# Reordering the index-query projection around the index-key duplication on the tensor engine, with new PSUM banks for two of its tiles

A Trainium2 kernel in raw Bass, reviewed for correctness before it was run.

## The reference

~~~python
import math
import jax, jax.numpy as jnp
from jax import lax
import numpy as np
D_MODEL = 1024
BATCH = 1
SEQ = 512
DEPTH = 2
N_MIXERS = 2
N_HEADS = 16
A_LATENT = 128
A_VHEAD = 64
IDX_HEADS = 8
IDX_DIM = 64
TOPK_MAX = 256
Q_BLOCK = 128
B_KV_HEADS = 2
B_HEAD_DIM = 64
WINDOW = 128
D_FF = ((8 * D_MODEL + 3 * 256 - 1) // (3 * 256)) * 256
REL_BUCKETS = 32
REL_MAX_DIST = 128
EPS = 1e-6
A_SIZES = [N_HEADS * A_LATENT, A_LATENT, IDX_HEADS * IDX_DIM, IDX_DIM, IDX_HEADS]
A_IN = sum(A_SIZES)
B_SIZES = [N_HEADS * B_HEAD_DIM, B_KV_HEADS * B_HEAD_DIM, B_KV_HEADS * B_HEAD_DIM]
B_IN = sum(B_SIZES)
N_A_LAYERS = (DEPTH + 1) // 2
N_B_LAYERS = DEPTH // 2
kernel_name = "hybrid_dsa_swa_sink_t5bias_swiglu"
def _split(proj, sizes):
    offs, o = [], 0
    for s in sizes[:-1]:
        o += s
        offs.append(o)
    return jnp.split(proj, offs, axis=-1)
def rms_norm(x, g):
    xf = x.astype(jnp.float32)
    y = xf * lax.rsqrt(jnp.mean(xf * xf, axis=-1, keepdims=True) + EPS)
    return (y * g.astype(jnp.float32)).astype(x.dtype)
def rel_bucket(rel):
    n = jnp.maximum(rel, 0)
    max_exact = REL_BUCKETS // 2
    nf = jnp.maximum(n, max_exact).astype(jnp.float32)
    large = max_exact + (jnp.log(nf / max_exact) / math.log(REL_MAX_DIST / max_exact)
                         * (REL_BUCKETS - max_exact)).astype(jnp.int32)
    large = jnp.minimum(large, REL_BUCKETS - 1)
    return jnp.where(n < max_exact, n, large)
def dsa_mixer(h, w_in, latent_g, w_uv, w_out, rel_bias):
    B, T, _ = h.shape
    H, R = N_HEADS, A_LATENT
    k_sel = min(TOPK_MAX, T // 4)
    nblk = T // Q_BLOCK
    q_lat, c_kv, q_idx, k_idx, w_idx = _split(h @ w_in, A_SIZES)
    q_lat = q_lat.reshape(B, T, H, R)
    q_idx = q_idx.reshape(B, T, IDX_HEADS, IDX_DIM)
    c_kv = rms_norm(c_kv, latent_g)
    w_idx = w_idx * (IDX_HEADS ** -0.5)
    def to_blocks(a):
        return jnp.moveaxis(a.reshape((B, nblk, Q_BLOCK) + a.shape[2:]), 1, 0)
    s_pos = jnp.arange(T)
    def block(args):
        i, qlb, qib, wib = args
        t_pos = i * Q_BLOCK + jnp.arange(Q_BLOCK)
        dots = jnp.einsum('bqjd,bsd->bqjs', qib, k_idx) * (IDX_DIM ** -0.5)
        score = jnp.einsum('bqj,bqjs->bqs', wib, jax.nn.relu(dots)).astype(jnp.float32)
        causal = s_pos[None, :] <= t_pos[:, None]
        score = jnp.where(causal[None], score, -jnp.inf)
        _, idx = lax.top_k(score, k_sel)
        valid = idx <= t_pos[None, :, None]
        kv = jax.vmap(lambda c, ix: c[ix])(c_kv, idx)
        logits = jnp.einsum('bqhr,bqkr->bhqk', qlb, kv).astype(jnp.float32) * (R ** -0.5)
        bias = rel_bias[rel_bucket(t_pos[None, :, None] - idx)]
        logits = logits + jnp.transpose(bias, (0, 3, 1, 2)).astype(jnp.float32)
        logits = jnp.where(valid[:, None], logits, -jnp.inf)
        p = jax.nn.softmax(logits, axis=-1).astype(kv.dtype)
        return jnp.einsum('bhqk,bqkr->bqhr', p, kv)
    o = lax.map(block, (jnp.arange(nblk), to_blocks(q_lat), to_blocks(q_idx), to_blocks(w_idx)))
    o = jnp.moveaxis(o, 0, 1).reshape(B, T, H, R)
    o = jnp.einsum('bthr,hrd->bthd', o, w_uv).reshape(B, T, H * A_VHEAD)
    return o @ w_out
def swa_mixer(h, w_in, b_in, sinks, w_out, b_out, rel_bias):
    B, T, _ = h.shape
    W, G, KV, Dh = WINDOW, N_HEADS // B_KV_HEADS, B_KV_HEADS, B_HEAD_DIM
    nb = T // W
    q, k, v = _split(h @ w_in + b_in, B_SIZES)
    q = q.reshape(B, nb, W, KV, G, Dh)
    k = k.reshape(B, nb, W, KV, Dh)
    v = v.reshape(B, nb, W, KV, Dh)
    def with_prev(a):
        prev = jnp.pad(a, ((0, 0), (1, 0), (0, 0), (0, 0), (0, 0)))[:, :-1]
        return jnp.concatenate([prev, a], axis=2)
    kk, vv = with_prev(k), with_prev(v)
    logits = jnp.einsum('bnqkgd,bnskd->bnkgqs', q, kk).astype(jnp.float32) * (Dh ** -0.5)
    rel = (W + jnp.arange(W))[:, None] - jnp.arange(2 * W)[None, :]
    in_win = (rel >= 0) & (rel < W)
    key_exists = (jnp.arange(nb)[:, None] * W + jnp.arange(2 * W)[None, :] - W) >= 0
    mask = in_win[None] & key_exists[:, None, :]
    bias = rel_bias[rel_bucket(rel)].reshape(W, 2 * W, KV, G)
    logits = logits + jnp.transpose(bias, (2, 3, 0, 1)).astype(jnp.float32)
    logits = jnp.where(mask[None, :, None, None], logits, -jnp.inf)
    sink = jnp.broadcast_to(sinks.reshape(KV, G)[None, None, :, :, None, None].astype(jnp.float32),
                            logits.shape[:-1] + (1,))
    p = jax.nn.softmax(jnp.concatenate([logits, sink], axis=-1), axis=-1)[..., :-1]
    o = jnp.einsum('bnkgqs,bnskd->bnqkgd', p.astype(vv.dtype), vv)
    return o.reshape(B, T, N_HEADS * Dh) @ w_out + b_out
def swiglu(h, w_gate_up, w_down):
    g, u = jnp.split(h @ w_gate_up, 2, axis=-1)
    return (jax.nn.silu(g) * u) @ w_down
def setup_inputs(seed: int = 0) -> dict:
    key = jax.random.key(seed)
    ks = jax.random.split(key, 20)
    f = jnp.float32
    def w(k, shape, fan_in):
        return jax.random.normal(k, shape, f) * (fan_in ** -0.5)
    def gain(k, shape):
        return 1.0 + 0.02 * jax.random.normal(k, shape, f)
    return {
        "x": jax.random.normal(ks[0], (BATCH, SEQ, D_MODEL), f),
        "rel_bias": 0.5 * jax.random.normal(ks[1], (REL_BUCKETS, N_HEADS), f),
        "attn_norm": gain(ks[2], (DEPTH, D_MODEL)),
        "ffn_norm": gain(ks[3], (DEPTH, D_MODEL)),
        "final_norm": gain(ks[4], (D_MODEL,)),
        "a_w_in": w(ks[5], (N_A_LAYERS, D_MODEL, A_IN), D_MODEL),
        "a_latent_norm": gain(ks[6], (N_A_LAYERS, A_LATENT)),
        "a_w_uv": w(ks[7], (N_A_LAYERS, N_HEADS, A_LATENT, A_VHEAD), A_LATENT),
        "a_w_out": w(ks[8], (N_A_LAYERS, N_HEADS * A_VHEAD, D_MODEL), N_HEADS * A_VHEAD),
        "b_w_in": w(ks[9], (N_B_LAYERS, D_MODEL, B_IN), D_MODEL),
        "b_b_in": 0.02 * jax.random.normal(ks[10], (N_B_LAYERS, B_IN), f),
        "b_sinks": 0.5 * jax.random.normal(ks[11], (N_B_LAYERS, N_HEADS), f),
        "b_w_out": w(ks[12], (N_B_LAYERS, N_HEADS * B_HEAD_DIM, D_MODEL), N_HEADS * B_HEAD_DIM),
        "b_b_out": 0.02 * jax.random.normal(ks[13], (N_B_LAYERS, D_MODEL), f),
        "ffn_w_gate_up": w(ks[14], (DEPTH, D_MODEL, 2 * D_FF), D_MODEL),
        "ffn_w_down": w(ks[15], (DEPTH, D_FF, D_MODEL), D_FF),
    }
def reference(x, rel_bias, attn_norm, ffn_norm, final_norm,
              a_w_in, a_latent_norm, a_w_uv, a_w_out,
              b_w_in, b_b_in, b_sinks, b_w_out, b_b_out,
              ffn_w_gate_up, ffn_w_down):
    for layer in range(DEPTH):
        j = layer // N_MIXERS
        h = rms_norm(x, attn_norm[layer])
        if layer % N_MIXERS == 0:
            x = x + dsa_mixer(h, a_w_in[j], a_latent_norm[j], a_w_uv[j], a_w_out[j], rel_bias)
        else:
            x = x + swa_mixer(h, b_w_in[j], b_b_in[j], b_sinks[j], b_w_out[j], b_b_out[j], rel_bias)
        h = rms_norm(x, ffn_norm[layer])
        x = x + swiglu(h, ffn_w_gate_up[layer], ffn_w_down[layer])
    return rms_norm(x, final_norm)
_drawn_inputs = setup_inputs
def setup_inputs(seed=0):
    import zlib
    import numpy as np
    out = dict(_drawn_inputs(seed))
    spreads = {}
    factors = {'ffn_norm': 2.842,
     'final_norm': 8.289,
     'a_latent_norm': 6.796,
     'b_b_in': 21.914,
     'b_sinks': 31.51,
     'b_b_out': 18.451}
    for name, (base, spread) in spreads.items():
        noise = np.random.default_rng([zlib.crc32(name.encode()), seed]).standard_normal(out[name].shape)
        drawn = base * np.exp(spread * noise) if base else spread * noise
        out[name] = __import__('jax').numpy.asarray(drawn.astype(out[name].dtype))
    for name, factor in factors.items():
        out[name] = (out[name] * factor).astype(out[name].dtype)
    return out
~~~

## The kernel before

This version passed the check below.

Parts that the change does not touch are left out, as marked.

~~~python
from contextlib import ExitStack
import numpy as np
import concourse.bass as bass
from concourse import mybir
F32 = mybir.dt.float32
F32R = mybir.dt.float32r
ALU = mybir.AluOpType
ACT = mybir.ActivationFunctionType
P = 128
D = 1024
T = 512
DM = D // P
NB = T // P
FF = 2816
FT = FF // P
H = 16
R = 128
DH = 64
JI = 8
TOPK = 128
BUCKETS, MAX_DIST = 32, 128
EPS = 1e-6
BIG = 1e30
TAKEN = -3e38
A_CKV, A_QI, A_KI = H * R, H * R + R, H * R + R + JI * DH
OFF = [0, P, 3 * P, 6 * P]
CAUSAL = 10 * P
OFFB = [0, P, 3 * P, 5 * P]
WIN = 7 * P
C_ID, C_DUP, C_CAUSAL, C_HOT = 0, P, 2 * P, 3 * P
ROW_A, ROW_B = 640, 384
GLEN = ROW_A + ROW_B
C_END = C_HOT + GLEN
# ... lines 34 to 37 left out
SLOT = 2048
KD = FT // 2
CUT_WIDE, CUT_DOWN = (1024, 2048), (768, KD * P)
# ... lines 41 to 51 left out
SQ_BANK = (4, 5, 7)
B_OUT_BANK = (4, 1, 2, 3, 0, 1, 2, 3)
# ... lines 54 to 70 left out
def trunk(nc, x_in, rel_bias, par_in, a_w_in, a_w_uv, a_w_out, b_w_in, b_sinks, b_w_out,
          w_gate_up, w_down, consts, bias_row, bias_toep, out):
    ctx = ExitStack()
    with ctx:
        def sb(name, shape, dt=F32, where=ctx):
            return where.enter_context(nc.sbuf_tensor(name, shape, dt))
        def sem(name):
            return ctx.enter_context(nc.semaphore(name))
# ... lines 79 to 132 left out
        am.close()
        qi_hi, qi_lo = q_hi[:, 8:12, :], q_lo[:, 8:12, :]
        ki_hi, ki_lo = q_hi[:, 12, :], q_lo[:, 12, :]
        kw = prob0[:, 0:T]
# ... lines 137 to 182 left out
        ps = ctx.enter_context(nc.psum_tensor("ps", [P, 8, T], F32))
# ... lines 184 to 186 left out
        G_ATTN, G_FFN, G_FINAL, B_IN, B_OUT, G_LAT = (0, 8), (16, 24), 32, 40, 50, 58
        GAIN = [G_ATTN[0], G_FFN[0], G_ATTN[1], G_FFN[1]]
# ... lines 189 to 206 left out
        kw_done, ki_dup, ki_h, ki_l, w_tr, w_done = (sem(n) for n in
                                                     ("kw_done", "ki_dup", "ki_h", "ki_l", "w_tr", "w_done"))
        qi_h, qi_l = sem("qi_h"), sem("qi_l")
        dots, relu_done, acc_done, acc_zero = sem("dots"), sem("relu_done"), sem("acc_done"), sem("acc_zero")
        craw_done, csq_done, css_sum, cstd_done, crstd_done, cn_done = (
# ... lines 212 to 242 left out
        TAB = 16
# ... lines 244 to 457 left out
                    b_normalise(k, a)
                if k in (1, 3, 5):
                    split_lo(S_BQ + 3 + k // 2)
            for n in range(S_BO + 2, S_F1 + 2):
                split_lo(n)
            feed_forward(S_F1, S_D1)
        @block.tensor
        def _(pe):
            def mm3(dst, wh, wl, xh, xl, start, stop, **kw):
                nc.tensor.matmul(dst, wh, xh, start=start, stop=False, **kw)
                nc.tensor.matmul(dst, wh, xl, start=False, stop=False, **kw)
                return nc.tensor.matmul(dst, wl, xh, start=False, stop=stop, **kw)
            def mm3_two(dst, wh, wl, xh, xl):
                for w, x, first, end in ((wh, xh, True, False), (wh, xl, False, False), (wl, xh, False, True)):
                    for u in range(2):
                        last = nc.tensor.matmul(dst[u], w[u], x[u], start=first, stop=end)
                return last
            def tile(dst, n, it, col, ncol, rhs_hi, rhs_lo, k0=0, nk=DM, start=True, stop=True):
                second = 0 if S_BQ <= n < S_BO else (CUT_DOWN if nk == KD else CUT_WIDE)[0] // ncol
                for k in range(nk):
                    if col == 0 and k in (0, second):
                        pe.wait_ge(lo_done, 2 * n + 1 + (k >= second) + 4 * it)
                    c = k * ncol + col
                    last = mm3(dst, w_hi[:, n % 2, c:c + P], w_lo[:, n % 2, c:c + P],
                               rhs_hi(k0 + k), rhs_lo(k0 + k), start and k == 0, stop and k == nk - 1)
                last.then_inc(unit_done, 1)
            def first_tiles(dst, n, e, ks=range(DM)):
                for k in ks:
                    if k in (0, CUT_WIDE[0] // 256):
                        pe.wait_ge(lo_done, 2 * n + 1 + (k > 0))
                    pe.wait_ge(xlo_done, DM * e + k + 1)
                    for u in range(2):
                        c = k * 256 + u * P
                        last = mm3(dst[u], w_hi[:, n % 2, c:c + P], w_lo[:, n % 2, c:c + P],
                                   xh(k), xl(k), k == 0, k == DM - 1)
                        if k == DM - 1:
                            last.then_inc(unit_done, 1)
            def xh(k):
                return xs_hi[:, k * T:(k + 1) * T]
            def xl(k):
                return xs_lo[:, k * T:(k + 1) * T]
            def norm_sum(e):
                pe.wait_ge(ss_done, DM * (e + 1))
                nc.tensor.matmul(ps[:, 6, :], ones[:, :], ss[:, :], start=True, stop=True).then_inc(ss_sum, 1)
            def x_turn(half):
                pe.wait_ge(x_in_s[half], 16 * NB)
                for m in range(half * DM // 2, (half + 1) * DM // 2):
                    if m == 6:
                        pe.wait_ge(g_done, 2)
                    for t in range(NB):
                        last = nc.tensor.transpose(ps[:, m, t * P:(t + 1) * P],
                                                   x_tok[:, t, m * P:(m + 1) * P], ident)
                    last.then_inc(x_tr, 1)
            pe.wait_ge(id_in, 16)
            pe.wait_ge(small_in, 16)
            nc.tensor.transpose(ps[:, 7, 0:59], par_rows[:, :], ident[0:59, 0:59]).then_inc(par_t, 1)
            x_turn(0)
            pe.wait_ge(hot_in, 32)
            pe.wait_ge(rel_one, 1)
            pe.wait_ge(par_done, 1)
            nc.tensor.matmul(ps[0:H, 6, :], rel_sb[:, :], hot[:, 0:T], start=True, stop=True).then_inc(g_mm, 1)
            nc.tensor.matmul(ps[0:H, 7, 0:GLEN - T], rel_sb[:, :], hot[:, T:GLEN], start=True, stop=True).then_inc(g_mm, 1)
            x_turn(1)
            pe.wait_ge(x_new, 2)
            first_tiles((ps[:, 0, :], ps[:, 1, :]), 0, 0)
            pe.wait_ge(x_new, 4)
            tile(ps[:, 2, :], 1, 0, 0, 256, xh, xl)
            pe.wait_ge(set_up, 3)
            norm_sum(0)
            tile(ps[:, 3, :], 1, 0, P, 256, xh, xl)
            pe.wait_ge(kw_done, 2)
            pe.wait_ge(tab_in, TAB)
            nc.tensor.matmul(ps[:, 4, :], dup, kw[0:DH, :], start=True, stop=True).then_inc(ki_dup, 1)
            for i in range(1, NB):
                last = nc.tensor.transpose(ps[:, 7, i * JI:(i + 1) * JI], kw[DH:DH + JI, i * P:(i + 1) * P],
                                           ident[DH:DH + JI, DH:DH + JI])
            last.then_inc(w_tr, 1)
            pe.wait_ge(craw_done, 1)
            tile(ps[:, 0, :], 2, 0, 0, 256, xh, xl)
            tile(ps[:, 1, :], 2, 0, P, 256, xh, xl)
            pe.wait_ge(ki_l, 1)
            for i in range(1, NB):
                h = i - 1
                n = S_A2 + h // 2
                pe.wait_ge(qa_done, h + 1)
                pe.wait_ge(lo_done, 2 * n + 2)
                def dots_two(j):
                    d = h * JI + j
                    if d >= 4:
                        pe.wait_ge(relu_done, d - 2)
                    else:
                        pe.wait_ge(qi_l, d + 2)
                    r = (slice(0, DH), slice(DH, P))
                    n_keys = (i + 1) * P
                    mm3_two([ps[:, (d + u + 2) % 4, 0:n_keys] for u in range(2)],
                            [qi_hi[q, j // 2, i * P:(i + 1) * P] for q in r],
                            [qi_lo[q, j // 2, i * P:(i + 1) * P] for q in r],
                            [ki_hi[q, 0:n_keys] for q in r], [ki_lo[q, 0:n_keys] for q in r]).then_inc(dots, 2)
                def query(ks):
                    for k in ks:
                        c = k * 256 + (h % 2) * P
                        last = mm3(ps[:, 4 + h % 2, :], w_hi[:, n % 2, c:c + P], w_lo[:, n % 2, c:c + P],
                                   xh(k), xl(k), k == 0, k == DM - 1)
                    return last
                lead = 2 if i == 1 else 0
                if lead:
                    query(range(0, lead))
                dots_two(0)
                dots_two(2)
                query(range(lead, 4 + lead // 2))
                dots_two(4)
                dots_two(6)
                query(range(4 + lead // 2, DM)).then_inc(unit_done, 1)
            pe.wait_ge(csq_done, 1)
            nc.tensor.matmul(ps[:, 6, :], ones[:, :], sq[:, 0, :], start=True, stop=True).then_inc(css_sum, 1)
            pe.wait_ge(relu_done, 3 * JI)
            pe.wait_ge(qa_done, 4)
            tile(ps[:, 3, :], S_A2 + 1, 0, P, 256, xh, xl)
            def q_tile(v, i):
                pe.wait_ge(qa_done, 4 * i + v + 3)
                tile(ps[:, v, :], S_A2 + 2 + v // 2, i, (v % 2) * P, 256, xh, xl)
            with pe.Fori(0, 2) as i:
                for v in range(4):
                    q_tile(v, i)
            for v in range(3):
                q_tile(v, 2)
            def out_first(s0, hi, lo, done, ks, per=1):
                for k in ks:
                    pe.wait_ge(done, per * (k + 1))
                    pe.wait_ge(lo_done, 2 * s0 + 2)
                    for u in range(2):
                        c = k * 256 + u * P
                        last = mm3(ps[:, u, :], w_hi[:, s0 % 2, c:c + P], w_lo[:, s0 % 2, c:c + P],
                                   hi[:, k, :], lo[:, k, :], k == 0, k == DM - 1)
                        if k == DM - 1:
                            last.then_inc(unit_done, 1)
            def out_rest(s0, e, hi, lo, m0=2):
                for m in range(m0, DM):
                    if m >= 4:
                        pe.wait_ge(x_new, DM * e + m - 3)
                    tile(ps[:, m % 4, :], s0 + m // 2, 0, (m % 2) * P, 256,
                         lambda k: hi[:, k, :], lambda k: lo[:, k, :])
            def values(j):
                s, h0 = j % 4, 8 * (j // 4)
                if j == 0:
                    pe.wait_ge(cT_l, 1)
                    pe.wait_ge(uvl_done, 1)
                if j >= 4:
                    pe.wait_ge(av_l, j - 3)
                mm3(ps[:, 4 + s, :], cT_hi[:, s * P:(s + 1) * P], cT_lo[:, s * P:(s + 1) * P],
# ... lines 608 to 671 left out
            def feed_forward(layer, e, s_gu, s_d):
                def ff_tile(j, it=0):
                    for v in range(2):
                        if j >= 2:
                            pe.wait_ge((gate_done, up_done)[v], FT * layer + j - 1 + 2 * it)
                        tile(ps[:, 2 * (j % 2) + v, :], s_gu + j, it, v * P, 256, xh, xl)
                pe.wait_ge(x_new, DM * e + 6)
                first_tiles((ps[:, 0, :], ps[:, 1, :]), s_gu, e)
# ... lines 680 to 684 left out
                def down_tile(m, it):
                    pe.wait_ge(x_new, DM * (e + 1) + m - 1 + 2 * it)
                    for c in range(2):
                        pe.wait_ge(al_done, FT * layer + KD * (c + 1))
                        tile(ps[:, 4 + m % 2, :], s_d + 2 * m + c, 2 * it, 0, P,
                             lambda k: act_hi[:, k, :], lambda k: act_lo[:, k, :],
                             k0=c * KD, nk=KD, start=c == 0, stop=c == 1)
# ... lines 692 to 715 left out
            for u in range(2):
                tile(ps[:, 2 + u, :], S_BQ, 0, u * P, 256, xh, xl)
            pe.wait_ge(kvb_done, 2)
            for s in range(NB):
                last = nc.tensor.transpose(ps[:, 7, s * P:(s + 1) * P], kv[:, 1, s * P:(s + 1) * P], ident)
            last.then_inc(v_tr, 1)
            def b_project(u, ks):
# ... lines 723 to 726 left out
                for k in ks:
                    c = k * 256 + (u % 2) * P
                    last = mm3(ps[:, 4, :], w_hi[:, n % 2, c:c + P], w_lo[:, n % 2, c:c + P],
                               xh(k), xl(k), k == 0, k == DM - 1)
                if ks[-1] == DM - 1:
                    last.then_inc(unit_done, 1)
# ... lines 733 to 836 left out
            last.then_inc(ss_sum, 1)
        @block.scalar
        def _(act):
            def split_hi(n, it=0, after=0):
                for half in range(2):
                    split_half(n, half, it, after)
            def split_half(n, half, it=0, after=0):
                if half == 0 and n == 0:
                    act.wait_ge(raw_fore, 32)
                elif half == 0 or n == 0:
                    act.wait_ge(raw_full[n % 2], 32 * (n // 2 + 1) + 32 * it)
                    if n >= 2:
                        act.wait_ge(unit_done, after)
                nc.scalar.copy(pieces(w_hi, n)[half], pieces(raw, n)[half]).then_inc(hi_done, 1)
            def split_after(m, it=0):
                split_hi(m + 2, it, units_through(m) + (1 if is_down(m) else 2) * 2 * it)
            def new_x(e, m, par, gain=None):
                c = DM * e + m
                n0 = held(act, c + 1)
                n1 = held(act, c - 1)
                act.wait_ge(tab_in, TAB)
                act.wait_ge(x_new, n0)
                if gain is not None:
                    nc.scalar.activation(xs_hi_m(m), x[:, m, :], ACT.Copy,
                                         scale=params[:, bass.ds(gain + m, 1)]).then_inc(xhi_done, 1)
                if e > 0 or m >= 2:
                    act.wait_ge(tab_in, TAB)
                    act.wait_ge(ss_done, n1)
                nc.scalar.activation(sq[:, par, :], x[:, m, :], ACT.Square).then_inc(sq_done, 1)
            def xs_hi_m(m):
                return xs_hi[:, bass.ds(m * T, T)]
            def norm(e):
                act.wait_ge(ss_sum, e + 1)
                nc.scalar.activation(std[:, :], ps[:, 6, :], ACT.Sqrt, bias=eps[:, 0:1], scale=1.0 / D)\
                    .then_inc(std_done, 1)
            def load_table(func):
                nc.scalar.activation(spare[:, 0:1], eps[:, :], func)
            act.dma_start(par_rows[:, :], par_in).then_inc(small_in, 16)
            for half in range(2):
                c = slice(half * T, (half + 1) * T)
                for t in (1, 3):
                    act.dma_start(x_tok[:, t, c], x_in[0, t * P:(t + 1) * P, c]).then_inc(x_in_s[half], 16)
                if half == 0:
                    act.dma_start(hot[:, :], consts[0:BUCKETS + 1, C_HOT:C_END]).then_inc(hot_in, 16)
                    act.dma_start(rel_sb[0:BUCKETS, :], rel_bias).then_inc(hot_in, 16)
            act.wait_ge(set_up, 4)
            load_table(ACT.Sqrt)
            act.wait_ge(par_done, 1)
            for m in range(DM):
                act.wait_ge(x_tr, m + 1)
                nc.scalar.activation(xs_hi_m(m), ps[:, m, :], ACT.Copy,
                                     scale=params[:, GAIN[0] + m:GAIN[0] + m + 1]).then_inc(xhi_done, 1)
                if m in (1, 5):
                    split_half(0, m // 4)
            split_hi(1)
            for m in range(DM):
                act.wait_ge(x_new, DM if m < 3 else m + 1)
                if m >= 3:
                    act.wait_ge(ss_done, m - 2)
                nc.scalar.activation(ps[:, SQ_BANK[m % 3], :], x[:, m, :], ACT.Square).then_inc(sq_done, 1)
            split_after(0)
            norm(0)
            act.wait_ge(ki_dup, 1)
            nc.scalar.copy(ki_hi, ps[:, 4, :]).then_inc(ki_h, 1)
            for u in range(2):
                act.wait_ge(unit_done, u + 3)
                nc.scalar.copy(qi_hi[:, u, :], ps[:, 2 + u, :]).then_inc(qi_h, 1)
            split_after(1)
            for u in range(2):
                act.wait_ge(unit_done, u + 5)
                nc.scalar.copy(qi_hi[:, 2 + u, :], ps[:, u, :]).then_inc(qi_h, 1)
            split_after(2)
            def q_head(h):
                act.wait_ge(qa_done, h + 3)
                nc.scalar.copy(q_hi[:, h, :], q_new[h % 2]).then_inc(qh_done, 1)
            act.wait_ge(craw_done, 1)
            act.wait_ge(ss_done, DM)
            nc.scalar.activation(sq[:, 0, :], c_raw, ACT.Square).then_inc(csq_done, 1)
            for i in range(1, NB):
                for j in range(JI):
                    d = (i - 1) * JI + j
                    act.wait_ge(dots, d + 1)
                    if d >= 4:
                        act.wait_ge(acc_done, d - 3)
                    nc.scalar.activation(relu[:, d % 4, 0:(i + 1) * P], ps[:, (d + 2) % 4, 0:(i + 1) * P],
                                         ACT.Relu).then_inc(relu_done, 1)
                if i == 2:
                    split_after(S_A2)
                    q_head(0)
            q_head(1)
            act.wait_ge(css_sum, 1)
            nc.scalar.activation(std[:, :], ps[:, 6, :], ACT.Sqrt, bias=eps[:, 0:1], scale=1.0 / R)\
                .then_inc(cstd_done, 1)
            load_table(ACT.Exp)
            act.wait_ge(cn_done, 1)
            nc.scalar.copy(cT_hi[:, :], c_nrm).then_inc(cT_h, 1)
            act.wait_ge(uv_full, 16)
            act.wait_ge(acc_done, 3 * JI)
            nc.scalar.copy(uv_hi[:, :, :], uv_raw[:, :, :]).then_inc(uvh_done, 1)
            act.wait_ge(id_in, 16)
            nc.scalar.copy(ident_r[:, :], ident).then_inc(id_done, 1)
            q_head(2)
            for i in range(5):
                split_after(S_A2 + 1 + i)
                q_head(2 * i + 3)
                q_head(2 * i + 4)
            for h in range(13, H - 1):
                q_head(h)
            def value_hi(j):
                s, h0 = j % 4, 8 * (j // 4)
                act.wait_ge(av_mm, j + 1)
                nc.scalar.copy(v_slot(w_hi, h0, s), ps[:, 4 + s, :]).then_inc(av_h, 1)
            def split_late(n, half, heads):
                act.wait_ge(raw_full[n % 2], 32 * (n // 2 + 1))
                act.wait_ge(o_done, heads)
                nc.scalar.copy(pieces(w_hi, n)[half], pieces(raw, n)[half]).then_inc(hi_done, 1)
            def turned_hi(h):
                par = h % 2
                for t, (b, c0, n) in enumerate(((2, 7 * P, 3 * P), (1, 4 * P, 3 * P), (0, 0, 4 * P))):
                    act.wait_ge(pt_done, 3 * h + t + 1)
                    if h >= 2 and t == 0:
                        act.wait_ge(o_done, h - 1)
                    nc.scalar.copy(pt_hi[:, par, c0:c0 + n], ps[:, 3 + b, 0:n]).then_inc(pth_done, 1)
            def exponents(k):
                par = k % 2
                for i in range(NB):
                    at = prob[par][:, OFF[i]:OFF[i] + (i + 1) * P]
                    act.wait_ge(neg_done, 4 * k + i + 1)
                    nc.scalar.activation(at, at, ACT.Exp, bias=low[:, par, i:i + 1], scale=-1.0,
                                         accum_out=rsum[:, par, i:i + 1]).then_inc(exp_done, 1)
            def heads_hi(h):
                act.wait_ge(o_done, h + 1)
                nc.scalar.copy(oT_hi[own(h), h // 2, :], ps[own(h), 6 + h % 2, :]).then_inc(oTh_done, 1)
            for j in range(4):
                value_hi(j)
            exponents(0)
            exponents(1)
            q_head(H - 1)
            for j in range(4, 8):
                value_hi(j)
            for k in range(2, H + 3):
# ... lines 978 to 993 left out
            def feed_forward(layer, e, s_gu, s_d):
                norm(e)
                load_table(ACT.Silu)
                def ff_tile(j, it=0):
# ... lines 998 to 1003 left out
                    act.wait_ge(glu_done, n0)
                    nc.scalar.copy(act_hi[:, j + 2 * it, :], glu[:, j % 2, :]).then_inc(ah_done, 1)
                with act.Fori(0, (FT - 2) // 2) as i:
                    ff_tile(0, i)
# ... lines 1008 to 1033 left out
                else:
                    nc.scalar.copy(spare[:, 1:2], eps[:, :]).then_inc(y_copied, 2)
                    down_tile(0)
                    down_tile(1)
# ... lines 1038 to 1042 left out
            def y_copy(m, par):
                n0 = held(act, m + 1)
                act.wait_ge(tab_in, TAB)
                act.wait_ge(y_tr, n0)
                nc.scalar.copy(y_tok[:, :, bass.ds(m * P, P)],
                               ps[:, par, :].rearrange("p (t c) -> p t c", t=NB)).then_inc(y_copied, 1)
            load_table(ACT.Sqrt)
# ... lines 1050 to 1058 left out
            act.wait_ge(kvb_done, 1)
            nc.scalar.copy(bk_hi[:, :], kv[:, 0, :]).then_inc(bkh_done, 1)
            act.wait_ge(nqb_done, 1)
            def b_q(j):
# ... lines 1063 to 1072 left out
            for a in range(2):
                nc.scalar.copy(v_hi[:, a, :, a * DH:(a + 1) * DH],
                               ps[:, 7, :].rearrange("p (s c) -> p s c", s=NB)[:, :, a * DH:(a + 1) * DH])\
                    .then_inc(vh_done, 1)
            act.wait_ge(sink_in, 16)
            def b_heads_hi(h):
                act.wait_ge(bo_done, h + 1)
                nc.scalar.copy(bo_hi[:, h, :], ps[:, 7, :]).then_inc(boh_done, 1)
            def b_turned_hi(h, a):
                for b, n in enumerate((4 * P, 3 * P)):
                    act.wait_ge(bpt_done, 4 * h + 2 * a + b + 1)
                    if h >= 2:
                        act.wait_ge(bo_done, h - 1)
                    nc.scalar.copy(bpt_hi[:, h % 2, a, b * 4 * P:b * 4 * P + n], ps[:, 5 + b, 0:n]).then_inc(bpth_done, 1)
            def b_exponents(k, a):
                par, j = k % 2, k + a * (H // 2)
# ... lines 1089 to 1114 left out
            load_table(ACT.Sqrt)
            out_proj(S_BO, 3)
            feed_forward(1, 3, S_F1, S_D1)
            act.wait_ge(ss_sum, 5)
            nc.scalar.activation(std[:, 0:NB], ps[:, 6, 0:NB], ACT.Sqrt, bias=eps[:, 0:1], scale=1.0 / D)\
                .then_inc(std_done, 1)
            y_copy(DM - 1, 1)
            act.wait_ge(rstd_done, 5)
            act.wait_ge(y_copied, DM + 2)
            for t in (1, 3):
                nc.scalar.activation(y_tok[:, t, :], y_tok[:, t, :], ACT.Copy, scale=rstd[:, t:t + 1])\
                    .then_inc(y_out[1], 1)
        @block.vector
        def _(dve):
            def lo_part(dst, src, hi, done):
                nc.vector.tensor_tensor(dst, src, hi, ALU.subtract).then_inc(done, 1)
            def new_x(e, m, par, gain=None):
                c = DM * e + m
                if gain is not None:
                    dve.wait_ge(xhi_done, c + 1)
                    nc.vector.scalar_tensor_tensor(xs_lo[:, bass.ds(m * T, T)], x[:, m, :],
                                                   params[:, bass.ds(gain + m, 1)],
                                                   xs_hi[:, bass.ds(m * T, T)].bitcast(F32),
                                                   ALU.mult, ALU.subtract).then_inc(xlo_done, 1)
                dve.wait_ge(sq_done, c + 1)
                if not (isinstance(c, int) and c == 0):
                    dve.wait_ge(ss_done, c)
                nc.vector.tensor_tensor(ss[:, :], ss[:, :], sq[:, par, :], ALU.add).then_inc(ss_done, 1)
            def norm(e):
                dve.wait_ge(std_done, e + 1)
                nc.vector.reciprocal(rstd[:, :], std[:, :]).then_inc(rstd_done, 1)
                nc.vector.memset(ss[:, :], 0.0).then_inc(ss_zero, 1)
                dve.wait_ge(rstd_done, e + 1)
                dve.wait_ge(ss_zero, e + 1)
            nc.vector.memset(rel_sb[BUCKETS:BUCKETS + 1, :], 1.0).then_inc(rel_one, 1)
            nc.vector.memset(rsum[:, :, :], 0.0).then_inc(qa_done, 2)
            nc.vector.memset(top8[:, :, :], 0.0).then_inc(topk, 1)
            dve.wait_ge(par_t, 1)
            nc.vector.tensor_copy(params[:, :], ps[:, 7, 0:59]).then_inc(par_done, 1)
            dve.wait_ge(par_done, 1)
            for m in range(DM):
                dve.wait_ge(xhi_done, m + 1)
                nc.vector.scalar_tensor_tensor(xs_lo[:, m * T:(m + 1) * T], ps[:, m, :],
                                               params[:, GAIN[0] + m:GAIN[0] + m + 1],
                                               xs_hi[:, m * T:(m + 1) * T].bitcast(F32),
                                               ALU.mult, ALU.subtract).then_inc(xlo_done, 1)
                nc.vector.tensor_copy(x[:, m, :], ps[:, m, :]).then_inc(x_new, 1)
                if m == 1:
                    dve.wait_ge(g_mm, 2)
                    nc.vector.tensor_copy(g_sb[:, 0:T], ps[0:H, 6, :]).then_inc(g_done, 1)
                    nc.vector.tensor_copy(g_sb[:, T:GLEN], ps[0:H, 7, 0:GLEN - T]).then_inc(g_done, 1)
            dve.wait_ge(set_up, 3)
            for m in range(DM):
                dve.wait_ge(sq_done, m + 1)
                if m:
                    dve.wait_ge(ss_done, m)
                nc.vector.tensor_tensor(ss[:, :], ss[:, :], ps[:, SQ_BANK[m % 3], :], ALU.add).then_inc(ss_done, 1)
            norm(0)
            dve.wait_ge(unit_done, 1)
            nc.vector.tensor_tensor(kw[0:DH, :], ps[0:DH, 0, :], rstd[0:DH, :], ALU.mult).then_inc(kw_done, 1)
            nc.vector.tensor_copy(kw[DH:DH + JI, :], ps[DH:DH + JI, 0, :]).then_inc(kw_done, 1)
            dve.wait_ge(unit_done, 2)
            nc.vector.tensor_tensor(c_raw, ps[:, 1, :], rstd[:, :], ALU.mult).then_inc(craw_done, 1)
            dve.wait_ge(ki_h, 1)
            lo_part(ki_lo, ps[:, 4, :], ki_hi.bitcast(F32), ki_l)
            dve.wait_ge(w_tr, 1)
            nc.vector.tensor_copy(w_col[:, :, :].rearrange("p i j -> p (i j)"), ps[:, 7, JI:4 * JI])\
                .then_inc(w_done, 1)
            for u in range(4):
                dve.wait_ge(qi_h, u + 1)
                lo_part(qi_lo[:, u, :], ps[:, (2, 3, 0, 1)[u], :], qi_hi[:, u, :].bitcast(F32), qi_l)
            def q_scale(h, bank, par):
                dve.wait_ge(unit_done, U_A2 + 1 + h)
                if not (isinstance(h, int) and h < 2):
                    dve.wait_ge(ql_done, h - 1)
                nc.vector.scalar_tensor_tensor(q_new[par], ps[:, bank, :], -float(R) ** -0.5, rstd[:, :],
                                               ALU.mult, ALU.mult).then_inc(qa_done, 1)
            def topk_round(r):
                for i in range(1, NB):
                    n0 = held(dve, 6 * r + 1)
                    dve.wait_ge(acc_done, 3 * JI)
                    dve.wait_ge(topk, n0)
                    nc.vector.max(top8[:, i - 1, :], work[:, OFF[i] - P:OFF[i] - P + (i + 1) * P])\
                        .then_inc(topk, 1)
                for i in range(1, NB):
                    row = work[:, OFF[i] - P:OFF[i] - P + (i + 1) * P]
                    n0 = held(dve, 6 * r + 1 + i)
                    dve.wait_ge(acc_done, 3 * JI)
                    dve.wait_ge(topk, n0)
                    nc.vector.match_replace(out=row, in_to_replace=top8[:, i - 1, :], in_values=row,
                                            imm_value=TAKEN).then_inc(topk, 1)
            dve.wait_ge(w_done, 1)
            dve.wait_ge(acc_zero, 3)
            for i in range(1, NB):
                n = (i + 1) * P
                row = work[:, OFF[i] - P:OFF[i] - P + n]
                for j in range(JI):
                    d = (i - 1) * JI + j
                    dve.wait_ge(relu_done, d + 1)
                    if j:
                        dve.wait_ge(acc_done, d)
                    nc.vector.scalar_tensor_tensor(row, relu[:, d % 4, 0:n], w_col[:, i - 1, j:j + 1], row,
                                                   ALU.mult, ALU.add).then_inc(acc_done, 1)
                q_scale(i - 1, 4 + (i - 1) % 2, (i - 1) % 2)
            dve.wait_ge(cstd_done, 1)
            nc.vector.reciprocal(std[:, :], std[:, :]).then_inc(crstd_done, 1)
            dve.wait_ge(crstd_done, 1)
            nc.vector.scalar_tensor_tensor(c_nrm, c_raw, params[:, G_LAT:G_LAT + 1], std[:, :],
                                           ALU.mult, ALU.mult).then_inc(cn_done, 1)
            dve.wait_ge(cT_h, 1)
            lo_part(cT_lo[:, :], c_nrm, cT_hi[:, :].bitcast(F32), cT_l)
            for r in range(4):
                topk_round(r)
            q_scale(3, 3, 1)
            with dve.Fori(0, 2) as it:
                for v in range(4):
                    topk_round(4 * it + v + 4)
                    q_scale(4 * it + v + 4, v, v % 2)
            topk_round(12)
            q_scale(12, 0, 0)
            topk_round(13)
            topk_round(14)
            q_scale(13, 1, 1)
            topk_round(15)
            q_scale(14, 2, 0)
            dve.wait_ge(topk, 6 * TOPK // 8 + 1)
            for i in range(1, NB):
                n = (i + 1) * P
                nc.vector.tensor_scalar(mask[:, OFF[i] - P:OFF[i] - P + n], work[:, OFF[i] - P:OFF[i] - P + n],
                                        TAKEN / 2, BIG, ALU.is_ge, ALU.mult).then_inc(mask_done, 1)
            def lowest(k):
                par = k % 2
                if k == 0:
                    dve.wait_ge(ql_done, H - 1)
                dve.wait_ge(toep_full[par], 16 * (k // 2 + 1))
                for i in range(NB):
                    n = (i + 1) * P
                    b, c0 = ((0, 0), (0, P), (1, 0), (2, 0))[i]
                    dve.wait_ge(lg_done, 3 * k + b + 1)
                    nc.vector.tensor_tensor_reduce(
                        out=prob[par][:, OFF[i]:OFF[i] + n], in0=ps[:, b, c0:c0 + n],
                        in1=toep[:, par, T - n:T], scale=1.0, scalar=3e38, op0=ALU.add, op1=ALU.min,
                        accum_out=low[:, par, i:i + 1]).then_inc(neg_done, 1)
            def value_lo(j):
                s, h0 = j % 4, 8 * (j // 4)
                dve.wait_ge(av_h, j + 1)
                lo_part(v_slot(w_lo, h0, s), ps[:, 4 + s, :], v_slot(w_hi, h0, s).bitcast(F32), av_l)
            def turned_lo(h):
                par = h % 2
                for t, (b, c0, n) in enumerate(((2, 7 * P, 3 * P), (1, 4 * P, 3 * P), (0, 0, 4 * P))):
                    dve.wait_ge(pth_done, 3 * h + t + 1)
                    lo_part(pt_lo[:, par, c0:c0 + n], ps[:, 3 + b, 0:n],
                            pt_hi[:, par, c0:c0 + n].bitcast(F32), ptl_done)
            def heads_lo(h):
                dve.wait_ge(oTh_done, h + 1)
                lo_part(oT_lo[own(h), h // 2, :], ps[own(h), 6 + h % 2, :],
                        oT_hi[own(h), h // 2, :].bitcast(F32), oTl_done)
            def invert(h):
# ... lines 1273 to 1351 left out
            dve.wait_ge(bkh_done, 1)
            lo_part(bk_lo[:, :], kv[:, 0, :], bk_hi[:, :].bitcast(F32), bkl_done)
            def b_scale(u):
                dve.wait_ge(unit_done, U_BQ + 1 + u)
# ... lines 1356 to 1372 left out
            for a in range(2):
                lo_part(v_lo[:, a, :, a * DH:(a + 1) * DH],
                        ps[:, 7, :].rearrange("p (s c) -> p s c", s=NB)[:, :, a * DH:(a + 1) * DH],
                        v_hi[:, a, :, a * DH:(a + 1) * DH].bitcast(F32), vl_done)
            def b_heads_lo(h):
                dve.wait_ge(boh_done, h + 1)
                lo_part(bo_lo[:, h, :], ps[:, 7, :], bo_hi[:, h, :].bitcast(F32), bol_done)
            def b_invert(k):
                par = k % 2
# ... lines 1382 to 1387 left out
            def b_turned_lo(h, a):
                for b, n in enumerate((4 * P, 3 * P)):
                    c0 = b * 4 * P
                    dve.wait_ge(bpth_done, 4 * h + 2 * a + b + 1)
                    lo_part(bpt_lo[:, h % 2, a, c0:c0 + n], ps[:, 5 + b, 0:n],
                            bpt_hi[:, h % 2, a, c0:c0 + n].bitcast(F32), bptl_done)
            def b_lowest(k, a):
# ... lines 1395 to 1437 left out
_INS = ['x', 'rel_bias', 'parameter_rows', 'a_w_in', 'a_w_uv', 'a_w_out', 'b_w_in', 'b_sinks', 'b_w_out',
# ... lines 1439 to 1443 left out
def kernel(**inputs):
# ... lines 1445 to 1450 left out
    for name in _INS:
        a = np.ascontiguousarray(inputs[name])
        arrays[f"in_{name}"] = a
        args.append(nc.dram_tensor(f"in_{name}", a.shape, F32, kind="ExternalInput").ap())
    arrays["in_tables"] = tables()
    args.append(nc.dram_tensor("in_tables", (P, C_END), F32, kind="ExternalInput").ap())
    args.append(nc.dram_tensor("bias_row", (H, GLEN), F32, kind="Internal").ap())
    args.append(nc.dram_tensor("bias_toep", (H, P, T), F32, kind="Internal").ap())
    args.append(nc.dram_tensor("out_x", (1, T, D), F32, kind="ExternalOutput").ap())
# ... lines 1460 to 1463 left out
~~~

## The change

The tensor engine used to wait for the vector engine's normalised index key before it projected the third weight slab. The change issues the first half of that slab directly after the second slab, so that projection fills the time in which the norm factor and `kw` are made. Its result goes to PSUM bank 5, free since the sums of squares were read, because banks 0 and 1 still hold unread projections. The second half moves to bank 0, and the ScalarE and VectorE high/low splits read banks 5 and 0 accordingly.

~~~diff
--- before.py
+++ after.py
@@ -524,18 +524,18 @@
             tile(ps[:, 2, :], 1, 0, 0, 256, xh, xl)
             pe.wait_ge(set_up, 3)
             norm_sum(0)
             tile(ps[:, 3, :], 1, 0, P, 256, xh, xl)
+            tile(ps[:, 5, :], 2, 0, 0, 256, xh, xl)
             pe.wait_ge(kw_done, 2)
             pe.wait_ge(tab_in, TAB)
             nc.tensor.matmul(ps[:, 4, :], dup, kw[0:DH, :], start=True, stop=True).then_inc(ki_dup, 1)
             for i in range(1, NB):
                 last = nc.tensor.transpose(ps[:, 7, i * JI:(i + 1) * JI], kw[DH:DH + JI, i * P:(i + 1) * P],
                                            ident[DH:DH + JI, DH:DH + JI])
             last.then_inc(w_tr, 1)
             pe.wait_ge(craw_done, 1)
-            tile(ps[:, 0, :], 2, 0, 0, 256, xh, xl)
-            tile(ps[:, 1, :], 2, 0, P, 256, xh, xl)
+            tile(ps[:, 0, :], 2, 0, P, 256, xh, xl)
             pe.wait_ge(ki_l, 1)
             for i in range(1, NB):
                 h = i - 1
                 n = S_A2 + h // 2
@@ -903,9 +903,9 @@
                 nc.scalar.copy(qi_hi[:, u, :], ps[:, 2 + u, :]).then_inc(qi_h, 1)
             split_after(1)
             for u in range(2):
                 act.wait_ge(unit_done, u + 5)
-                nc.scalar.copy(qi_hi[:, 2 + u, :], ps[:, u, :]).then_inc(qi_h, 1)
+                nc.scalar.copy(qi_hi[:, 2 + u, :], ps[:, (5, 0)[u], :]).then_inc(qi_h, 1)
             split_after(2)
             def q_head(h):
                 act.wait_ge(qa_done, h + 3)
                 nc.scalar.copy(q_hi[:, h, :], q_new[h % 2]).then_inc(qh_done, 1)
@@ -1181,9 +1181,9 @@
             nc.vector.tensor_copy(w_col[:, :, :].rearrange("p i j -> p (i j)"), ps[:, 7, JI:4 * JI])\
                 .then_inc(w_done, 1)
             for u in range(4):
                 dve.wait_ge(qi_h, u + 1)
-                lo_part(qi_lo[:, u, :], ps[:, (2, 3, 0, 1)[u], :], qi_hi[:, u, :].bitcast(F32), qi_l)
+                lo_part(qi_lo[:, u, :], ps[:, (2, 3, 5, 0)[u], :], qi_hi[:, u, :].bitcast(F32), qi_l)
             def q_scale(h, bank, par):
                 dve.wait_ge(unit_done, U_A2 + 1 + h)
                 if not (isinstance(h, int) and h < 2):
                     dve.wait_ge(ql_done, h - 1)
~~~

## The check

The check is the build for the chip, then a run in the instruction-level simulator with its race detector on. The run must end, and the outputs must be finite and agree with the reference within bounds. The ways it can end:

A. it passes
B. a data race: two accesses to the same memory (SBUF, PSUM or DRAM) that nothing orders, a PSUM bank conflict among them
C. a semaphore race: a wait that different increments can meet, or an increment or clear that is not ordered with a wait and can change what the wait sees
D. deadlock or hang: instructions wait on each other for ever, whether the build finds the cycle, the simulator stops, or the run times out
E. NaN or inf turns up in an output or on the way
F. wrong values: finite, but they differ from the reference by more than the check allows
G. a read of memory that was never written or still holds another tile's data, or an access out of bounds
H. the build refuses the kernel: no space, an operand or instruction that the hardware rules do not allow, or a check of the builder such as low-precision accumulation
I. the chip stops the program with an error

## The review, before the run

**Bank 5 before the early tile (the place with most to prove).** `SQ_BANK = (4, 5, 7)` makes ScalarE write squares into bank 5 for m = 1, 4, 7. VectorE reads each into `ss` and increments `ss_done`. `norm_sum(0)` waits `ss_done >= 8`, and it stands before the new tile in the same PE stream. All three bank-5 squares have therefore been read. The older contents, the transpose of x for m = 5, are covered too. Every square stands behind a ScalarE wait for `x_new` of at least 8, and `first_tiles` has waited for `xlo_done` up to 8. No reader or writer of bank 5 is left in flight.

**Bank 5 after the tile.** ScalarE reads it under `unit_done >= 5`, and VectorE reads it under `qi_h >= 3`. The next PE write to bank 5 is `query` for h = 1, in trip i = 2. In trip i = 1, `dots_two(2)` has already waited `qi_l >= 4`. That count follows the bank-5 subtraction, which itself follows the ScalarE copy. The `query` lead in trip 1 writes bank 4 and is guarded by `ki_l`.

**Bank 0.** Its old contents are read by the two `kw` instructions. PE waits `kw_done >= 2` and then `craw_done` before `tile(ps[:, 0, :], 2, 0, P, ...)`. The first dots write to bank 0 comes at d = 2, bank (2+0+2)%4 = 0, after `qi_l >= 4`. The fourth `qi_lo` subtraction reads bank 0, so it is finished by then.

**Bank 1.** The slab no longer writes it. Its last read is `c_raw`, and PE still waits `craw_done`. The dots write to bank 1, d = 2 with u = 1, comes later in PE order.

**Banks 2 and 3.** They are unchanged: `qi_l >= 2` before d = 0.

**Unit counts.** PE still finishes units in the order slab 0 (1, 2), slab 1 (3, 4), slab 2 column 0 (5), slab 2 column P (6). ScalarE waits `u + 5` and reads `(5, 0)[u]`. Unit 5 is in bank 5 and unit 6 in bank 0. VectorE uses `(2, 3, 5, 0)`, the same mapping, so `qi_hi` and `qi_lo` pieces 2 and 3 come from matching banks. The later `units_through` and `U_A2` waits see the same totals.

**Deadlock.** The early tile waits `lo_done` 5 and 6 before PE issues `ki_dup` and `w_tr`. ScalarE runs `split_after(0)`, which makes slab 2's high half, before `norm(0)` and before `act.wait_ge(ki_dup, 1)`. It needs the raw load and `unit_done` 2, which PE has already given. `ss_sum` and units 3 and 4 precede the tile, so `norm(0)`, `kw` and `c_raw` can proceed beside it. The remaining suspicion is the omitted code that makes the low half. It would have to wait before slab 2 on something raised only after PE passes the early tile, such as `ki_dup`, `w_tr`, `ki_l` or `qi_*`, for a cycle to form. The shown consumers of those semaphores are the PE, ScalarE and VectorE. Waits on `kw_done` or `craw_done` there would be harmless.

**Weights.** Slab 2 sits in slot 0. The column-0 tile waits for both halves, and the column-P tile follows in PE order. ScalarE refills the slot for slab 4 only after `units_through(2)` = 6.

**Bank conflicts.** While PE fills bank 5, ScalarE reads bank 6 and VectorE reads banks 0 and 1. While PE fills bank 0, the other engines use banks 2 to 5 and 7. As the PSUM page of the Trainium skill states, engines collide on a shared bank and quadrant; none of these pairs share a bank.

**Numerics and build.** The products, their order and their operands are the same. Each tile is one 512-column fp32 bank and begins with `start=True`. No shape or dtype changes.

The least trusted place is the early `lo_done` wait, because the producer of the low half is not shown.

A 93%, B 2%, C 1%, D 2.5%, E 0.2%, F 0.7%, G 0.2%, H 0.3%, I 0.1%

Forecast: A

## The result

The version passed the check.

## An earlier try

An earlier version of this change failed with a data race:

~~~text
PsumBankConflict: PSUM bank conflict (core 0): PE WRITE(ps) and the earlier DVE READ(ps) both use PSUM bank 4, partitions 0-31, and nothing orders them: the earlier instruction is DVE instruction #36 and engine PE is only synchronized with DVE instructions through #35. Two engines may not access one 2048-byte PSUM bank within the same 32-partition quadrant at the same time, reads included and whether or not their bytes overlap (here partitions 0-127 on DVE and 0-127 on PE): the bank is one single-ported RAM per partition and the hardware does not arbitrate. On trn2 the NEFF runs to completion and NRT reports TRAINIUM_NC_ERROR_TYPE_PSUM_COLLISION (NRT_EXEC_COMPLETED_WITH_ERR, code 1004), a colliding read can return corrupted data and a colliding Activation or DVE write is mostly dropped; measured for every pairing of a PE write, an Activation read or write and a DVE read or write in one block, clean across quadrants and across banks. Order the two with a semaphore wait, or put them on different banks. (neuron-cc's scheduler fences such pairs, in a pass concourse does not run; Tile serializes the accesses to each PSUM bank.)
[cut]
~~~

From that version to this one:

~~~diff
--- before.py
+++ after.py
@@ -529,29 +529,29 @@
             pe.wait_ge(kw_done, 2)
             pe.wait_ge(tab_in, TAB)
             nc.tensor.matmul(ps[:, 4, :], dup, kw[0:DH, :], start=True, stop=True).then_inc(ki_dup, 1)
             for i in range(1, NB):
                 last = nc.tensor.transpose(ps[:, 7, i * JI:(i + 1) * JI], kw[DH:DH + JI, i * P:(i + 1) * P],
                                            ident[DH:DH + JI, DH:DH + JI])
             last.then_inc(w_tr, 1)
             pe.wait_ge(craw_done, 1)
             tile(ps[:, 0, :], 2, 0, P, 256, xh, xl)
+            pe.wait_ge(ki_l, 1)
             for i in range(1, NB):
                 h = i - 1
                 n = S_A2 + h // 2
                 pe.wait_ge(qa_done, h + 1)
                 pe.wait_ge(lo_done, 2 * n + 2)
                 def dots_two(j):
                     d = h * JI + j
                     if d >= 4:
                         pe.wait_ge(relu_done, d - 2)
                     else:
-                        pe.wait_ge(ki_l, 1)
                         pe.wait_ge(qi_l, d + 2)
                     r = (slice(0, DH), slice(DH, P))
                     n_keys = (i + 1) * P
                     mm3_two([ps[:, (d + u + 2) % 4, 0:n_keys] for u in range(2)],
                             [qi_hi[q, j // 2, i * P:(i + 1) * P] for q in r],
                             [qi_lo[q, j // 2, i * P:(i + 1) * P] for q in r],
                             [ki_hi[q, 0:n_keys] for q in r], [ki_lo[q, 0:n_keys] for q in r]).then_inc(dots, 2)
                 def query(ks):
                     for k in ks:
~~~

## Which parts matter

Each of these was run through the same check:

- the change without its part at lines 528 to 528 (from `pe.wait_ge(kw_done, 2)`) of the kernel before: failed with a data race ("RaceCondition: Single-core race (core 0) / READ(w_lo) without proper synchronization with prior op WRITE(w_lo) which is Pool instruction #18, but this READ is only synchronized with Pool instructions through #17. / Prior Instruction I-416 :  PL TensorTensor wait:S[hi_done]>=5 out=[dt.float32r@w_lo_set:[[4096, 128], [1, 1024]]] in=[dt.float32@raw_set:[[4096, 128], [1, 1024]], dt.float32@w_hi_set:[[4096, 128], [1, 1024]]] op=AluOpType.subtract  update:S[lo_done]++1")
- the change without its part at lines 536 to 537 (from `tile(ps[:, 0, :], 2, 0, 0, 256, xh, xl)`) of the kernel before: failed with a data race ("RaceCondition: Single-core race (core 0) / WRITE(w_hi) without proper synchronization with prior op READ(w_hi) which is PE instruction #186, but this WRITE is only synchronized with PE instructions through #184. / Prior Instruction I-1051 :  PE Matmult out=[dt.float32@ps_set+512:[[4096, 128], [1, 512]]] in=[dt.float32r@xs_lo_set:[[4096, 128], [1, 512]], dt.float32r@w_hi_set+128:[[4096, 128], [1, 128]]] start_tensor_calc=False stop_tensor_calc=False tile_size=(128, 128) tile_position=(0, 0) ")
- the change without its part at lines 907 to 907 (from `nc.scalar.copy(qi_hi[:, 2 + u, :], ps[:, u, :]).then_inc(qi_h, 1)`) of the kernel before: failed with a data race ("PsumBankConflict: PSUM bank conflict (core 0): Activation READ(ps) and the earlier PE WRITE(ps) both use PSUM bank 0, partitions 0-31, and nothing orders them: the earlier instruction is PE instruction #176 and engine Activation is only synchronized with PE instructions through #157. Two engines may not access one 2048-byte PSUM bank within the same 32-partition quadrant at the same time, reads included and whether or not their bytes overlap (here partitions 0-127 on PE and 0-127 on Activation): the bank is one single-ported RAM per partition and the har")

## Why

The change moves one 24-matmul tile ahead of `ki_dup` and gives two results new banks. The points below carry it.

**Bank 5 is free when the early tile starts.** `SQ_BANK` sends the squares for m = 1, 4 and 7 to bank 5. VectorE reads each one and increments `ss_done`. `norm_sum(0)`, with `pe.wait_ge(ss_done, DM * (e + 1))`, stands earlier on PE, so all eight sums are done. Placing the tile above `norm_sum(0)` would lose that order (not run).

**Bank 5 and bank 0 are freed again in time.** In trip i = 1, `dots_two(2)` writes banks 0 and 1 after waiting `qi_l` for 4. The fourth subtraction, which reads bank 0, has then finished, and so has the third, which reads bank 5. PE next writes bank 5 in `query` for h = 1, later in PE order.

**Bank 4 needs `ki_l` before the loop.** The earlier try had this wait inside `dots_two`. In trip i = 1, `query(range(0, lead))` runs before the first `dots_two` and writes `ps[:, 4 + h % 2, :]`, which is bank 4. VectorE may still be reading that bank in `lo_part(ki_lo, ps[:, 4, :], ...)`.

Counting the VectorE block from its first memset, `c_raw` is instruction 35 and this `lo_part` is 36. The message names exactly these: PE was synchronised through #35 by `craw_done`, and the open read was #36. In this version `pe.wait_ge(ki_l, 1)` stands ahead of the loop, and the check passes.

**Tiles and `unit_done` must stay in step.** The partial runs decide this.

- Without the early tile, slab 2 has no column-0 tile. In `tile`, only `if col == 0 and k in (0, second)` waits on `lo_done`. The column-P tile then read `w_lo` with no order against the Pool write that waits `hi_done>=5`. The early tile therefore also carries the weight wait for its partner.
- With the old pair kept beside the early tile, slab 2 has three tiles. Counting PE instructions from `par_t`, the early tile is 133 to 156, the `dup` matmul 157, the transposes 158 to 160, the next tile 161 to 184, and the third starts at 185. The sixth unit is now #184. The message has a write of `w_hi` ordered only through #184, with nothing ordering it after the read by #186. That fits the slot refill after `units_through(2)`, though the message as printed does not name the writer.
- With ScalarE still reading bank `u`, nothing ordered its read of bank 0 against the write by PE #176. #176 lies inside the column-P tile (161 to 184), and ScalarE was ordered only through #157, the `ki_dup` matmul. Unit 5 is #156 and lies in bank 5, so `(5, 0)[u]` must match the order of issue.

**No cycle.** PE now waits for slab 2's low half before it issues `ki_dup`. On ScalarE, `split_after(0)`, which makes that slab's high half, precedes `act.wait_ge(ki_dup, 1)`. The Pool instruction in the message of the run without the early tile waits on `hi_done`. Had the split stood after the `ki_dup` wait, PE and ScalarE would have waited on each other (not run).

**Not settled.** The VectorE line was not left out on its own. By the code, the old tuple would read bank 0 for the third piece and bank 1 for the fourth, so a conflict or wrong values would follow (not run). No run shows whether the reordering saves time.

## On a chip

The pass shows ordered accesses and values within the check's bounds in the simulator, but nothing printed shows that the early tile shortens the run on a chip. The TensorE page of the Trainium skill says the array clock depends on how busy the array has recently been, so the gain has to be measured there.

## The review in hindsight

The forecast was right. The deciding steps were the walk of each bank from last reader to next writer, and the check that unit 5 lies in bank 5 and unit 6 in bank 0 on both ScalarE and VectorE.

The sentence "The `query` lead in trip 1 writes bank 4 and is guarded by `ki_l`" names the very order whose loss made the earlier try fail. "The column-0 tile waits for both halves, and the column-P tile follows in PE order" is what the run without the early tile confirms.

The remaining doubt was the producer of the low half. The message of the run without the early tile shows it to be a Pool instruction waiting on `hi_done`, which agrees with the absence of a cycle.

## What to carry to other kernels

When a tile of work moves earlier or to another bank, list for each bank the last reads and writes by other engines before it, the readers of its result and the next writer after them, and find the wait that separates each pair. A wait moved from before a loop into a helper no longer covers work issued before the first call of that helper.

Where a counting semaphore is the handoff, check that every reader's bank list follows the new order of issue and that the number of increments per weight slab is unchanged. Look also for waits that only one member of a group performs, because removing that member, or moving it after the others, can take the order away from them.
